# A change to a kernel

A Trainium2 kernel in raw Bass. Each change is traced through the code before it is run; then its result is given, and at the end why.

## The inputs

From the reference program:

~~~python
D_MODEL = 1024
BATCH = 1
SEQ = 256
DEPTH = 2
CTX_LEN = 256
GRID_W = 64
D_MIX = D_MODEL
DIFF_HEADS = 4
DIFF_HEAD_DIM = 32
DIFF_V_DIM = 2 * DIFF_HEAD_DIM
DIFF_WIDTH = DIFF_HEADS * DIFF_V_DIM
HGRN_HEADS = 4
HGRN_K = 128
HGRN_V = 128
HGRN_WIDTH = HGRN_HEADS * HGRN_V
HGRN_CHUNK = 32
SWA_Q_HEADS = 4
SWA_KV_HEADS = 2
SWA_GROUP = SWA_Q_HEADS // SWA_KV_HEADS
SWA_HEAD_DIM = 64
SWA_WIDTH = SWA_Q_HEADS * SWA_HEAD_DIM
WINDOW = 128
Q_BLOCK = 128
D_FF = 2816
N_EXPERTS = 8
TOP_K = 2
ROPE_BASE = 10000.0
NORM_EPS = 1e-6
IN_SIZES = (DIFF_WIDTH,) * 3 + (HGRN_WIDTH,) * 5 + (SWA_WIDTH, SWA_KV_HEADS * SWA_HEAD_DIM, SWA_KV_HEADS * SWA_HEAD_DIM)
D_IN = sum(IN_SIZES)
N_DENSE = (DEPTH + 1) // 2
N_MOE = DEPTH // 2
F32 = jnp.float32
kernel_name = 'hymba_style_diffusion_hybrid_trunk'
_drawn_inputs = setup_inputs
def setup_inputs(seed: int = 0) -> dict:
    key = jax.random.key(seed)
    ks = jax.random.split(key, 24)
    nrm = lambda k, shape, s: jax.random.normal(k, shape, F32) * s
    gain = lambda k, shape: 1.0 + 0.02 * jax.random.normal(k, shape, F32)
    return {
        'x': nrm(ks[0], (BATCH, SEQ, D_MODEL), 1.0),
        'c': nrm(ks[1], (BATCH, D_MODEL), 1.0),
        'ctx': nrm(ks[2], (BATCH, CTX_LEN, D_MODEL), 1.0),
        'c_ctx': nrm(ks[3], (D_MODEL,), 1.0),
        'ada_w': nrm(ks[4], (DEPTH, D_MODEL, 6 * D_MODEL), 0.5 * D_MODEL ** -0.5),
        'ada_b': nrm(ks[5], (DEPTH, 6 * D_MODEL), 0.02),
        'norm_mix_g': gain(ks[6], (DEPTH, D_MODEL)),
        'norm_ffn_g': gain(ks[7], (DEPTH, D_MODEL)),
        'w_in': nrm(ks[8], (DEPTH, D_MODEL, D_IN), D_MODEL ** -0.5),
        'w_out': nrm(ks[9], (DEPTH, D_MIX, D_MODEL), D_MIX ** -0.5),
        'diff_qk_norm_g': gain(ks[10], (DEPTH, 2, DIFF_HEAD_DIM)),
        'diff_lambda': nrm(ks[11], (DEPTH, 4, DIFF_HEAD_DIM), 0.1),
        'diff_subln_g': gain(ks[12], (DEPTH, DIFF_V_DIM)),
        'hgrn_lb_logits': nrm(ks[13], (2, DEPTH, HGRN_WIDTH), 0.5),
        'hgrn_norm_g': gain(ks[14], (DEPTH, HGRN_V)),
        'swa_qk_norm_g': gain(ks[15], (DEPTH, 2, SWA_HEAD_DIM)),
        'swa_sink': nrm(ks[16], (DEPTH, SWA_Q_HEADS), 0.5),
        'ffn_w1': nrm(ks[17], (N_DENSE, D_MODEL, D_FF), D_MODEL ** -0.5),
        'ffn_w3': nrm(ks[18], (N_DENSE, D_MODEL, D_FF), D_MODEL ** -0.5),
        'ffn_w2': nrm(ks[19], (N_DENSE, D_FF, D_MODEL), D_FF ** -0.5),
        'moe_router': nrm(ks[20], (N_MOE, D_MODEL, N_EXPERTS), D_MODEL ** -0.5),
        'moe_w1': nrm(ks[21], (N_MOE, N_EXPERTS, D_MODEL, D_FF), D_MODEL ** -0.5),
        'moe_w3': nrm(ks[22], (N_MOE, N_EXPERTS, D_MODEL, D_FF), D_MODEL ** -0.5),
        'moe_w2': nrm(ks[23], (N_MOE, N_EXPERTS, D_FF, D_MODEL), D_FF ** -0.5),
    }
def setup_inputs(seed=0):
    import zlib
    import numpy as np
    out = dict(_drawn_inputs(seed))
    spreads = {}
    factors = {'norm_mix_g': 6.389,
     'norm_ffn_g': 3.872,
     'diff_qk_norm_g': 8.0,
     'diff_lambda': 2.712,
     'diff_subln_g': 50.52,
     'hgrn_lb_logits': 8.0,
     'hgrn_norm_g': 6.904,
     'swa_qk_norm_g': 8.0,
     'swa_sink': 8.0}
    for name, (base, spread) in spreads.items():
        noise = np.random.default_rng([zlib.crc32(name.encode()), seed]).standard_normal(out[name].shape)
        drawn = base * np.exp(spread * noise) if base else spread * noise
        out[name] = jnp.asarray(drawn.astype(out[name].dtype))
    for name, factor in factors.items():
        out[name] = (out[name] * factor).astype(out[name].dtype)
    return out
~~~

## The kernel

This version passes the check below. Parts that the changes do not touch are left out, as marked.

~~~python
from contextlib import ExitStack
import math
import numpy as np
import concourse.bass as bass
import concourse.mybir as mybir
F32 = mybir.dt.float32
U8 = mybir.dt.uint8
BF16 = mybir.dt.bfloat16
I32 = mybir.dt.int32
ALU = mybir.AluOpType
ACT = mybir.ActivationFunctionType
AX = mybir.AxisListType
P = 128
D = 1024
KC = D // P
NT = 4
# ... lines 17 to 21 left out
N_EXP = 8
# ... lines 23 to 29 left out
K_ID, K_TRI, K_ONE, K_IOTA, K_C32, K_S32, K_C64, K_S64, K_SWA, K_REV, K_SELT, K_E12, K_SEL8 = range(13)
K_WIDTH = {K_ID: 128, K_TRI: 128, K_ONE: 128, K_IOTA: 128, K_C32: 64, K_S32: 64, K_C64: 128,
           K_S64: 128, K_SWA: 256, K_REV: 16, K_SELT: 256, K_E12: 24, K_SEL8: 8}
K_AT = {k: sum(K_WIDTH[j] for j in range(k)) for k in K_WIDTH}
K_ALL = sum(K_WIDTH.values())
def constants():
# ... lines 36 to 43 left out
    put(K_IOTA, np.broadcast_to(i, (P, P)))
    tok = np.arange(2 * P)
    row, col = tok // GRID_W, tok % GRID_W
    for dim, kc, ks in ((32, K_C32, K_S32), (64, K_C64, K_S64)):
# ... lines 48 to 50 left out
        for half, pos in enumerate((row, col)):
            ang = (pos.astype(np.float32)[:, None] * inv[None, :]).astype(np.float32).astype(np.float64)
            a = half * 2 * nf
# ... lines 54 to 56 left out
        put(kc, c.reshape(2, P, dim).transpose(1, 0, 2).reshape(P, 2 * dim))
# ... lines 58 to 84 left out
def trunk(nc, t):
    ctx = ExitStack()
    with ctx:
# ... lines 88 to 90 left out
        def S(name):
            if name not in sems:
                sems[name] = ctx.enter_context(nc.semaphore(name))
            return sems[name]
        X = sb("X", [P, NT, D])
        GATE = sb("GATE", [P, 2, 2, D])
# ... lines 97 to 113 left out
        ROUT = sb("ROUT", [P, KC, N_EXP])
# ... lines 115 to 117 left out
        def B(i):
            return PS[:, i, :]
        def kc(name, w=None):
            return K[:, K_AT[name]:K_AT[name] + (w or K_WIDTH[name])]
        ident = kc(K_ID)
        def A(at, *shape):
            n = int(np.prod(shape))
            a = int(at * 256)
            v = ARENA[:, a:a + n]
            names = "abcde"[:len(shape)]
            if len(shape) == 1:
                return v
            return v.rearrange(f"p ({' '.join(names)}) -> p {' '.join(names)}", **dict(zip(names[1:], shape[1:])))
        ST = [A(0, NH, 512), A(8, NH, 512)]
# ... lines 132 to 134 left out
        FG = [A(56, NH, 512), A(64, NH, 512)]
        TB = [A(108, 1024), A(112, 1024)]
        SST = A(56, 3, 2, NH, P)
        KDT = A(68, 2, NH, P)
        V = A(72, NT, 512)
        G = A(80, NT, 512)
        AQK = A(88, NT, 512)
# ... lines 142 to 148 stand in the diff
        TMP2 = A(116, NT, 512)
        QKT = A(108, 4, 512)
        CT = A(116, 3, 512)
        AST = A(122, 6, 32, 2)
        EX = A(24, 4, 2, 512)
        AT = A(124, 2, 512)
        SQ = A(124, NT, 256)
        SQJ = A(40, NT, 512)
# ... lines 157 to 162 left out
        def parts(at, kib, *shape):
            v = ARENA[:, 256 * at:256 * (at + kib)].bitcast(BF16).rearrange(
# ... lines 165 to 173 left out
        in_layer0 = {
            "proj_mm": 8 * NT, "proj_act": 5 * NT, "proj_dve": 3 * NT,
            "qk_sq": 2, "qk_ss": 2, "qk_ms": 2, "qk_rstd": 2, "qk_x": 1 + NT, "qk_gained": 4, "qk_turned": 12,
            "qk_rotated": 4,
            "s_kt": 6, "s_kd": 6, "s_kv": 6, "s_st": 6 * NH, "s_o": NT, "s_sq": NT * NH, "t_tp": 7,
            "t_act": 4, "t_dve": 3, "dp_x": NT, "o_gated": 2 * NT,
            "o_added": 2 * NT, "out_mm": 2 * NT}
# ... lines 181 to 183 left out
        for step in ("s", "mx", "nb", "exp", "r", "ratio", "p", "pt", "at", "pv", "o"):
            in_layer0["a_" + step] = 2 * NH * NT
# ... lines 186 to 195 left out
        def rows_of(v):
            return v.rearrange("p k n -> p (k n)").rearrange("p (c n) -> p c n", n=D)
        def item(key, place, pieces, used, split=False, part=lambda v: v):
            loads[place] += 16 * len(pieces)
            it = dict(place=place, full=loads[place], raw=part(RAW_AT[place]),
                      place_free=sorted({free[b] for b in BLOCKS[place] if b in free}),
                      loads=[(ada_view(RAW_AT[place]) if where == "ada" else
                              RAW_AT[place][:, :, where] if where else rows_of(part(RAW_AT[place])), src)
                             for where, src in pieces])
# ... lines 205 to 221 left out
        def proj_units(L):
            out = []
            lat = LAT_TILES if L == DEPTH - 1 else range(NT)
            for key, kind, c0, w, eng in (
# ... lines 226 to 229 left out
                for u in (lat if key == "bg" else range(4)):
                    out.append((key, u, kind, c0, w, eng))
# ... lines 232 to 234 left out
        def ada_item(L, j, place):
            i, kk = divmod(j, 4)
            src = t["ada_w"][L].rearrange("(k p) n -> p k n", p=P)[:, 2 * kk:2 * kk + 2, 2048 * i:2048 * i + 2048]
            item(("ada", L, j), place, [("ada", src)], ("ada_mm", 12 * L + j + 1))
# ... lines 239 to 247 left out
        for L in range(DEPTH):
# ... lines 249 to 252 left out
            for g, key in enumerate(dict.fromkeys(u[0] for u in units)):
                c0, w = next((u[3], u[4]) for u in units if u[0] == key)
# ... lines 255 to 259 left out
                else:
                    pieces = [(slice(0, w), cols(t["w_in"][L], c0, w))]
# ... lines 262 to 265 left out
            n_out = NT if L == 0 else 2
            for h in range(2):
                for half in range(2):
                    item(("out", L, h, half), f"H{half}",
                         [(slice(0, 512), cols(t["w_out"][L], 512 * h, 512)[:, 4 * half:4 * half + 4, :])],
                         ("out_half", 2 * L + h + 1) if half == 0 else ("out_mm", since(L, "out_mm") + n_out * (h + 1)),
                         split=True)
            if L == 0:
                for key in FFN_LOADS:
# ... lines 275 to 278 left out
                    elif key[0] == "w2":
                        rows = min(4 * P, D_FF - 4 * P * n)
                        src = t["ffn_w2"][0][4 * P * n:4 * P * n + rows, :].rearrange("(c p) n -> p c n", p=P)
                        item(key, place, [(None, src)], ("ffn_y_mm", n + 1), split=True,
# ... lines 283 to 297 left out
        def dve_split(dve, key):
            it = items[key]
            dve.wait_ge(S("split_hi"), it["number"])
            dve.tensor_tensor(it["lo"], it["raw"], it["hi"], ALU.subtract).then_inc(S("split_lo"), 1)
# ... lines 302 to 309 left out
        def stage_end(eng, me):
            eng.drain().then_inc(S(f"{me}_stage_done"), 1)
            stage_count[me] += 1
            for other in ENG:
                if other != me:
                    eng.wait_ge(S(f"{other}_stage_done"), stage_count[me])
        def rng(L):
            return (0, 1) if L < DEPTH - 1 else (1,)
        def tiles(L):
            return range(NT) if L < DEPTH - 1 else LAT_TILES
        block = ctx.enter_context(nc.Block())
        ADA_ACC = 7
        def ada_steps(L, i):
# ... lines 323 to 325 left out
            return turned + [("gate", 2 * (i - 1) + half, r) for half in range(2) for r in rng(L)]
# ... lines 327 to 329 left out
        for L in range(DEPTH):
# ... lines 331 to 335 left out
        def pe_ada_mm(pe, L, j):
# ... lines 337 to 348 left out
            if kk == 3:
                if i == 0:
                    pe.wait_ge(S("adab_loaded"), 16 * (L + 1))
                for g in range(4):
                    at = K_AT[K_E12] + 2 * (4 * i + g)
                    mm = pe.matmul(ps[32 * g:32 * g + 2, :], K[0:12, at:at + 2], ADAB[L][0:12, :], start=False, stop=True)
# ... lines 355 to 360 left out
        def pe_ada_spread(pe, L, i, step):
# ... lines 362 to 367 left out
            if kind == "turned":
                for c in range(4):
                    mm = pe.matmul(B(b)[:, 8 * c:8 * c + 8], MROW[L][:, P * c:P * c + P], kc(K_SEL8), start=True, stop=True)
# ... lines 371 to 375 left out
        def dve_ada_cp(dve, L, i, step):
# ... lines 377 to 379 left out
            if kind == "gate":
                half = g % 2
                dve.tensor_copy(gate(L, i - 1, r)[:, 512 * half:512 * half + 512], B(b)).then_inc(S("ada_cp"), 1)
                return
            src = B(b)[:, 0:32].rearrange("p (c m h r) -> p m h c r", c=4, m=2, h=2)
            for m in {0: (0, 1), 1: (3,), 2: (4,)}[i]:
                ins = dve.tensor_copy(MT[:, L, m, :, :].rearrange("p (h c) r -> p h c r", h=2), src[:, m % 2])
# ... lines 387 to 392 left out
        def norm_tiles(L, which):
            return list(range(NT)) if which == 0 else list(tiles(L))
        def act_norm(act, L, which):
# ... lines 396 to 398 left out
            for x in tt:
                if v == 0 and x % 2 == 0:
                    act.wait_ge(S("ctx_loaded" if x == 0 else "x_loaded"), 16)
                act.activation(A(0, D), X[:, x, :], ACT.Square,
# ... lines 403 to 415 left out
        def pool_norm(pool, L, which):
# ... lines 417 to 421 left out
            pool.tensor_scalar(STAT[:, 1, a:b], STAT[:, 0, a:b], 1.0 / D, EPS, ALU.mult, ALU.add).then_inc(S(n + "ms"), 1)
# ... lines 423 to 443 left out
        def pe_norm(pe, L, which):
# ... lines 445 to 447 left out
            for k in range(KC):
# ... lines 449 to 452 left out
                for x in tt:
                    mm = pe.transpose(B(k % 4)[:, P * x:P * x + P], XN[:, x, P * k:P * k + P], ident)
                mm.then_inc(S(n + "tp"), 1)
        FIRST = 6 * NT
        FILL_BANKS = (7, 6)
        def proj_places(L):
            seen = {"act": 0, "dve": 0}
            for n, (key, u, kind, c0, w, eng) in enumerate(proj_units(L)):
# ... lines 461 to 467 left out
        for i, at in ((1, (6, 6, 6, 7, 7)), (2, (16, 16, 17, 17, 18))):
            for step in range(5):
                ADA_IN_PROJ.setdefault(at[step], []).append(("spread", i, step))
# ... lines 471 to 496 left out
        def pe_proj_fill(pe, L, step):
            j, k = divmod(step, KC)
            if k == 0:
                key, u, kind, w, eng, bank, i = list(proj_places(L))[FIRST + j]
                if key == "bi" and u == 0 or key == "bg" and u == proj_units(L)[-1][1] - (NT if L == 0 else 2) + 1:
# ... lines 502 to 519 left out
        def act_proj_first(act, L):
            if L == 0:
                act_ada_row(act, 0, 1)
            for n in range(2 * NT, 5 * NT):
                if L == 0 and n == 3 * NT:
# ... lines 525 to 531 left out
        def dve_proj_first(dve, L):
            for n in range(2 * NT):
# ... lines 534 to 545 left out
            for n in range(5 * NT, 6 * NT):
                dve_proj_one(dve, L, n)
        def dve_qk(dve, L):
# ... lines 549 to 551 left out
            dve.wait_ge(S("proj_dve"), since(L, "proj_dve") + 2 * NT)
# ... lines 553 to 560 left out
            for x in range(NT):
                v = CQKV[:, x, 0:384].rearrange("p (g d) -> p g d", d=64)
                dve.tensor_tensor(v, v, bc(STAT[:, 2, 64 + 6 * x:70 + 6 * x], 2, 64), ALU.mult).then_inc(S(n + "x"), 1)
            dve.wait_ge(S(n + "x"), since(L, n + "x") + 1 + NT)
            for j in range(2):
                v = AQK[:, :, 256 * j:256 * j + 256].rearrange("p a (g d) -> p a g d", d=32)
                g = bc(bc(QKG[:, L, j, :], 1, 8), 1, NT)
                dve.tensor_tensor(v, v, g, ALU.mult).then_inc(S(n + "gained"), 1)
            for j, (a, b) in enumerate(((0, 256), (256, 384))):
                v = CQKV[:, :, a:b].rearrange("p a (g d) -> p a g d", d=64)
                g = bc(bc(SQKG[:, L, j, :], 1, (b - a) // 64), 1, NT)
                dve.tensor_tensor(v, v, g, ALU.mult).then_inc(S(n + "gained"), 1)
        def pool_qk(pool, L):
# ... lines 574 to 581 left out
            for x in LAT_TILES:
                for src, dim, g, kcos, ksin in ((AQK[:, x, :], 32, 16, K_C32, K_S32),
                                                (CQKV[:, x, 0:384], 64, 6, K_C64, K_S64)):
                    c = kc(kcos)[:, dim * (x - 2):dim * (x - 1)]
                    s = kc(ksin)[:, dim * (x - 2):dim * (x - 1)]
                    nf = dim // 4
                    w = g * dim
                    v = src.rearrange("p (g d) -> p g d", d=dim)
                    turned = TMP2[:, x, 0:w].rearrange("p (g h b f) -> p g h b f", h=2, b=2, f=nf)
                    halves = src.rearrange("p (g h b f) -> p g h b f", h=2, b=2, f=nf)
# ... lines 592 to 599 left out
                    pool.tensor_tensor(src, TMP[:, x, 0:w], TMP2[:, x, 0:w], ALU.add).then_inc(S(n + "rotated"), 1)
# ... lines 601 to 646 left out
        def dve_take(dve, L, d, n_level):
# ... lines 648 to 651 left out
            if n_level < 0:
                for h in range(NH):
                    src = B(4 * d + h)[:, a:].rearrange("p (x t) -> p x t", t=P)
                    dst = ST[d][:, h, a:].rearrange("p (x t) -> p x t", t=P)
                    ins = dve.tensor_tensor(dst, src, bc(ident, 1, nt), ALU.mult)
            else:
                for h in range(NH):
                    src = B(4 * d + h)[:, a:].rearrange("p (x t) -> p x t", t=P)
                    dst = ST[d][:, h, a:].rearrange("p (x t) -> p x t", t=P)
                    dve.wait_ge(S(n + "taken"), since(L, n + "taken") + n_level + 1)
                    ins = dve.copy_predicated(dst, bc(M8[:, d, n_level, :], 1, nt), src)
# ... lines 663 to 688 left out
        def pe_states(pe, L):
            n = "s_"
            for i in range(3):
                b0 = 4 * (i % 2)
                for d in range(2):
                    x = ORDER[d][i]
                    for h in range(NH):
                        mm = pe.transpose(B(b0 + d)[:, P * h:P * h + P], KE[d][:, h, P * x:P * x + P], ident)
                    mm.then_inc(S(n + "kt"), 1)
                for d in range(2):
# ... lines 699 to 702 left out
                    for h in range(NH):
                        mm = pe.matmul(B(b0 + 2 + d)[:, P * h:P * h + P], KDT[:, d, h, :], V[:, x, P * h:P * h + P],
# ... lines 705 to 736 left out
        def dve_states(dve, L):
# ... lines 738 to 740 left out
            for i in range(3):
                for d in range(2):
# ... lines 743 to 746 left out
                    for h in range(NH):
# ... lines 748 to 750 left out
                        else:
                            total = TB[d][:, NT * h + x:NT * h + x + 1]
# ... lines 753 to 756 left out
            for j, x in enumerate(tiles(L)):
                for h in range(NH):
                    c = slice(P * h, P * h + P)
                    dve.scalar_tensor_tensor(out=MIXB[:, x, c], in0=B(j)[:, c], scalar=STAT[:, 2, 48 + NH * j + h:49 + NH * j + h],
# ... lines 761 to 799 left out
        def pe_qkt(pe, L):
            n = "t_"
            pe.wait_ge(S("qk_rotated"), since(L, "qk_rotated") + 4)
            pe.wait_ge(S("proj_act"), since(L, "proj_act") + 3 * NT)
            pe.wait_ge(S("proj_dve"), since(L, "proj_dve") + 3 * NT)
            if L == 0:
                pe.wait_ge(S("ada_cp"), ada_end(0, 2))
            for b in range(7):
                for x in range(NT):
                    src = AQK[:, x, P * b:P * b + P] if b < 4 else CQKV[:, x, P * (b - 4):P * (b - 3)]
                    mm = pe.transpose(B(b)[:, P * x:P * x + P], src, ident)
# ... lines 811 to 822 left out
        def pe_att(pe, L):
# ... lines 824 to 828 left out
            for s in range(len(us) + 3):
                if s < len(us):
# ... lines 831 to 834 left out
                    if kind == "D":
# ... lines 836 to 840 left out
                    else:
# ... lines 842 to 844 left out
                        if lat:
                            o = 384 if x == 2 else 256
                            mm = pe.matmul(B(2 * (s % 2))[:, o:o + P], ident, kc(K_SWA)[:, P * (x - 2):P * (x - 1)],
# ... lines 848 to 851 left out
                if 2 <= s < len(us) + 2:
                    u = s - 2
                    pe.wait_ge(S(n + "p"), since(L, n + "p") + u + 1)
                    if u >= 1:
                        pe.wait_ge(S(n + "at"), since(L, n + "at") + u)
                    for k in range(keys(us[u][2]) // P):
                        mm = pe.transpose(B(4)[:, P * k:P * k + P], EX[:, u % 4, 0, P * k:P * k + P], ident)
                    mm.then_inc(S(n + "pt"), 1)
                if s >= 3:
                    u = s - 3
                    kind, h, x = us[u]
                    pe.wait_ge(S(n + "at"), since(L, n + "at") + u + 1)
# ... lines 864 to 866 left out
                    for k in range(nk):
                        v = AV[:, k, 64 * h:64 * h + 64] if kind == "D" else CQKV[:, k, 384 + 64 * (h // 2):448 + 64 * (h // 2)]
                        mm = pe.matmul(B(5)[:, 0:64], AT[:, u % 2, P * k:P * k + P], v, start=k == 0, stop=k == nk - 1)
                    mm.then_inc(S(n + "pv"), 1)
        def act_att(act, L):
            n, us = "a_", units(L)
            act_proj_one(act, L, FIRST)
            for s in range(len(us) + 3):
                if s < len(us):
# ... lines 876 to 880 left out
                    if kind == "D":
# ... lines 882 to 893 left out
                if 2 <= s < len(us) + 2:
# ... lines 895 to 899 left out
                    act.activation(AT[:, u % 2, 0:nk], B(4)[:, 0:nk], ACT.Copy).then_inc(S(n + "at"), 1)
            act_proj_one(act, L, len(proj_units(L)) - 1)
        def dve_att(dve, L):
            n, us = "a_", units(L)
            for s in range(len(us) + 4):
                if s >= 4:
# ... lines 906 to 908 left out
                    c = (0 if kind == "D" else 256) + 64 * h
                    dve.tensor_scalar(MIXAC[:, x, c:c + 64], B(5)[:, 0:64], AST[:, 4, u, 0:1], None,
                                      ALU.mult).then_inc(S(n + "o"), 1)
                if s < len(us):
# ... lines 913 to 915 left out
                    if kind == "D":
# ... lines 917 to 926 left out
                if 1 <= s <= len(us):
# ... lines 928 to 931 left out
                    if kind == "D":
# ... lines 933 to 946 left out
        def mix_block(x, k):
            if k in (2, 3, 4, 5):
                return MIXB[:, x, P * (k - 2):P * (k - 1)]
            c = P * k if k < 2 else P * (k - 4)
            return MIXAC[:, x, c:c + P]
        def pe_out(pe, L):
            n, ts = "o_", list(tiles(L))
            for k in range(KC):
                if k >= 4:
                    pe.wait_ge(S(n + "mt_lo"), KC * L + k - 3)
                for x in ts:
                    mm = pe.transpose(B(k % 4)[:, P * x:P * x + P], mix_block(x, k), ident)
                mm.then_inc(S(n + "tp"), 1)
            pe.wait_ge(S(n + "mt_lo"), KC * L + KC)
            for h in range(2):
                for half in range(2):
                    hi, lo = pe_parts(pe, ("out", L, h, half))
                    for i, x in enumerate(ts):
                        for j in range(KC // 2):
                            k = 4 * half + j
# ... lines 967 to 969 left out
                        if half == 1:
                            mm.then_inc(S("out_mm"), 1)
                    if half == 0:
                        mm.then_inc(S("out_half"), 1)
        def act_out(act, L):
            n, a = "o_", P * tiles(L)[0]
            for half in range(2):
                act_split(act, ("out", L, 0, half))
# ... lines 978 to 980 left out
            for half in range(2):
                act_split(act, ("out", L, 1, half))
        def dve_out(dve, L):
            n, ts = "o_", list(tiles(L))
            a = P * ts[0]
            for half in range(2):
                dve_split(dve, ("out", L, 0, half))
            for k in range(KC):
                dve.wait_ge(S(n + "mt_hi"), KC * L + k + 1)
                dve.tensor_tensor(MTL[:, k, a:], B(k % 4)[:, a:], MTH[:, k, a:],
                                  ALU.subtract).then_inc(S(n + "mt_lo"), 1)
            for half in range(2):
                dve_split(dve, ("out", L, 1, half))
# ... lines 994 to 1003 left out
        def pe_ffn(pe):
            pending = []
            for key in FFN_ITEMS:
# ... lines 1007 to 1010 left out
                elif key[0] == "w2":
# ... lines 1012 to 1016 left out
                    for c in range(4 * key[1], min(4 * key[1] + 4, FC)):
                        if c == 0 or c >= 20:
                            pe.wait_ge(S("ffn_lo"), FC - 2 if c == 0 else c + 1)
                        for x in range(NT):
                            for n, (a, w) in enumerate(((ACTH, hi), (ACTH, lo), (ACTL, hi))):
                                for h in range(2):
                                    at = D * (c - 4 * key[1]) + 512 * h
                                    mm = pe.matmul(B(2 * x + h), a[:, c, P * x:P * x + P], w[:, at:at + 512],
                                                   start=c == 0 and n == 0, stop=c == FC - 1 and n == 2)
                    mm.then_inc(S("ffn_y_mm"), 1)
                else:
                    b0, sem, ev = (0, "ffn_u_mm", "ffn_u") if key[0] == "w1" else (3, "ffn_v_mm", "ffn_act")
                    hi, lo, number = items[key]["hi"], items[key]["lo"], items[key]["number"]
                    pe.wait_ge(S("split_hi"), number)
                    for c in range(FT[key[1]][1] // P):
# ... lines 1032 to 1034 left out
                        for w in (hi, lo):
                            if c == 0 and w is lo:
                                pe.wait_ge(S("split_lo"), number)
                            for k in range(KC):
                                if i == 0 and key[0] == "w1" and w is hi:
                                    pe.wait_ge(S("in_lo"), k + 1)
                                for x in (HTH, HTL) if w is hi else (HTH,):
                                    mm = pe.matmul(B(b0 + i % 3), w[:, k, P * c:P * c + P], x[:, k, :],
# ... lines 1043 to 1068 left out
        def dve_ffn(dve):
            for k in range(KC):
                dve.wait_ge(S("in_hi"), k + 1)
                dve.tensor_tensor(HTL[:, k, :], HT[:, k, :], HTH[:, k, :], ALU.subtract).then_inc(S("in_lo"), 1)
            pending = None
            for key in FFN_ITEMS:
# ... lines 1075 to 1079 left out
                else:
# ... lines 1081 to 1086 left out
                    if key[0] == "w3":
# ... lines 1088 to 1093 left out
                        for i in chunks:
                            dve.wait_ge(S("ffn_hi"), i + 1)
                            dve.tensor_tensor(ACTL[:, i, :], UT[:, i % 4, :], ACTH[:, i, :],
                                              ALU.subtract).then_inc(S("ffn_lo"), 1)
            dve.wait_ge(S("ffn_y_mm"), 6)
            for i in range(8):
                x, h = i // 2, i % 2
                dve.tensor_tensor(FTMP[:, i, :], B(i), gate(0, 1, x // 2)[:, 512 * h:512 * h + 512],
                                  ALU.mult).then_inc(S("ffn_gated"), 1)
            for i in range(8):
                x, c = i // 2, slice(512 * (i % 2), 512 * (i % 2) + 512)
                dve.wait_ge(S("ffn_gated"), i + 1)
                dve.tensor_tensor(X[:, x, c], X[:, x, c], FTMP[:, i, :], ALU.add)
# ... lines 1107 to 1121 stand in the diff
        XLP = GATE[:, 1, :, :].rearrange("p a n -> p (a n)").bitcast(BF16).rearrange("p (h x n) -> p h x n", h=2, x=2)
        XLH, XLL = XLP[:, 0], XLP[:, 1]
        YE = GATE[:, 0, 1, :]
        Y = X[:, 0:2, :]
        RT = A(16, 9, 2, N_EXP)
        RV = A(17, 8, 2)
        NROUNDS = 3
        NIT = NROUNDS * N_EXP + 1
        POS = sb("POS", [P, 2, NIT])
        GT = MOLD[:, 1408:1408 + 8 * NIT].bitcast(F32).rearrange("p (x n) -> p x n", x=2)
        CNT = MOLD[:, 1776:1792].bitcast(F32)
        NROUND = sb("NROUND", [P, 1], I32)
        def pe_route(pe):
# ... lines 1135 to 1139 left out
            for x in range(2):
                for k in range(KC):
                    mm = pe.transpose(B(4 + 2 * x + k // 4)[:, P * (k % 4):P * (k % 4) + P],
                                      HT[:, k, 256 + P * x:384 + P * x], ident)
            mm.then_inc(S("r_rows"), 1)
            pe.wait_ge(S("r_sel"), 1)
            one, tri = kc(K_ONE), kc(K_TRI)
# ... lines 1147 to 1151 left out
        def dve_route(dve):
# ... lines 1153 to 1158 left out
            lg, rev = RT[:, 0, :, :], kc(K_REV).rearrange("p (x e) -> p x e", e=8)
# ... lines 1160 to 1169 left out
            then(dve.tensor_tensor(RV[:, 4, :], RV[:, 1, :], RV[:, 0, :], ALU.subtract))
# ... lines 1171 to 1177 left out
            then(dve.memset(POS[:, :, NROUNDS * N_EXP:NIT], -1.0))
            for c in range(NROUNDS):
                then(dve.tensor_tensor(GT[:, :, N_EXP * c:N_EXP * c + N_EXP], RT[:, 5, :, :], RT[:, 6, :, :], ALU.add))
# ... lines 1181 to 1184 left out
            for c in range(NROUNDS):
                then(dve.tensor_scalar(POS[:, :, N_EXP * c:N_EXP * c + N_EXP], RT[:, 7, :, :], -1.0 - SLOTS * c, None, ALU.add))
            then(dve.tensor_reduce(CNT[:, 0:1], B(1)[:, 16:24], AX.X, ALU.max))
            then(dve.tensor_scalar(CNT[:, 1:2], CNT[:, 0:1], float(SLOTS), 1.0, ALU.is_gt, ALU.add))
            then(dve.tensor_scalar(CNT[:, 2:3], CNT[:, 0:1], float(2 * SLOTS), None, ALU.is_gt))
            then(dve.tensor_tensor(CNT[:, 3:4], CNT[:, 1:2], CNT[:, 2:3], ALU.add))
            then(dve.tensor_copy(NROUND[:, :], CNT[:, 3:4]))
            dve.wait_ge(S("r_high"), 4)
            for j in range(4):
                x, c = j // 2, slice(512 * (j % 2), 512 * (j % 2) + 512)
                dve.tensor_tensor(XLL[:, x, c], B(4 + j), XLH[:, x, c], ALU.subtract)
# ... lines 1196 to 1204 left out
        UBANK, VBANK, YBANK, GBANK, TBANK = 0, 3, 6, 0, 2
        GROUPS = [(0, 4), (4, 8), (8, HB)]
        YBLOCKS = [(3 * j, 3 * j + 3) for j in range(6)] + [(18, 20), (20, 22)]
        USED, FULL = 20, 12
        def uv_bank(bank0, b):
            return B(bank0 + b // 4)[:, SLOTS * (b % 4):SLOTS * (b % 4) + SLOTS]
        def rounds(eng, body):
            n = eng.value_load(NROUND[0:1, 0:1], min_val=1, max_val=NROUNDS)
            with eng.Fori(0, n) as c:
                with eng.Fori(0, N_EXP) as e:
                    body(c * N_EXP + e, e)
        def piece_words(q):
            return 2 * HALF if q < 16 else D * (YBLOCKS[q - 16][1] - YBLOCKS[q - 16][0])
        def sp_slot_free(sp, i, q):
            if q < 8:
                sp.wait_ge(S("m_used"), USED * i + 13 + q)
            elif q % 4 == 3:
                sp.wait_ge(S("m_full"), FULL * i + 3 * (q // 4 - 1))
            else:
# ... lines 1224 to 1230 stand in the diff
                    if q < 16:
                        half, k = q // 8, 2 * (q % 4)
                        w = t["moe_w3" if q % 8 >= 4 else "moe_w1"][0, bass.ds(e, 1), P * k:P * k + 2 * P,
                                                                   HALF * half:HALF * half + HALF]
                        src = w.rearrange("a (k p) n -> p (a k) n", p=P)
                        dst = RAW[q % NSLOT][:, 0:2 * HALF].rearrange("p (k n) -> p k n", k=2)
                    else:
                        c0, c1 = YBLOCKS[q - 16]
                        w = t["moe_w2"][0, bass.ds(e, 1), P * c0:P * c1, :]
                        src = w.rearrange("a (c p) n -> p (a c) n", p=P)
                        dst = RAW[q % NSLOT][:, 0:D * (c1 - c0)].rearrange("p (c n) -> p c n", n=D)
                    sp.dma_start(dst, src).then_inc(S(f"m_raw{q % NSLOT}"), 16)
            rounds(sp, body)
        def pe_gather(pe, i):
            pe.wait_ge(S("m_onehot"), 2 * i + 2)
            for k in range(KC):
                for n, (part, x) in enumerate(((XLH, 0), (XLH, 1), (XLL, 0), (XLL, 1))):
                    mm = pe.matmul(B(GBANK + k // 4)[:, SLOTS * (k % 4):SLOTS * (k % 4) + SLOTS],
                                   part[:, x, P * k:P * k + P], PH[:, x, :], start=n == 0, stop=n == 3)
                if k % 4 == 3:
                    mm.then_inc(S("m_gathered"), 1)
        def pe_scatter(pe, x):
            for h in range(2):
# ... lines 1254 to 1260 stand in the diff
                    pe.matmul(B(YBANK + h)[0:SLOTS, a:a + 256], PT[:, 0, 0:SLOTS], flat, start=True, stop=True)
            pe_gather(pe, 0)
        def pe_moe(pe):
            def uv_piece(i, q, bank0):
                pe.wait_ge(S("m_lo"), NPIECE * i + q + 1)
                hi, lo = WHI[q % NSLOT], WLO[q % NSLOT]
                for n in range(2):
                    k = 2 * (q % 4) + n
                    for b in range(HB):
                        out, f = uv_bank(bank0, b), HALF * n + P * b
                        pe.matmul(out, hi[:, f:f + P], HEH[:, k, :], start=k == 0 and b % 4 == 0, stop=False,
                                  skip_group_check=True)
                        pe.matmul(out, hi[:, f:f + P], HEL[:, k, :], start=False, stop=False, skip_group_check=True)
                        mm = pe.matmul(out, lo[:, f:f + P], HEH[:, k, :], start=False, stop=k == KC - 1,
                                       skip_group_check=True)
                        if k == KC - 1 and b in (3, 7, HB - 1):
                            mm.then_inc(S("m_full"), 1)
                if q % 4 < 3:
                    mm.then_inc(S("m_used"), 1)
            def y_piece(i, q):
                pe.wait_ge(S("m_lo"), NPIECE * i + q + 1)
                hi, lo = WHI[q % NSLOT], WLO[q % NSLOT]
                c0, c1 = YBLOCKS[q - 16]
                for c in range(c0, c1):
# ... lines 1285 to 1291 stand in the diff
                            mm = pe.matmul(B(YBANK + h)[0:SLOTS, :], x, y[:, at:at + 512], start=c == 0 and n == 0,
                                           stop=c == FC - 1 and n == 2)
                mm.then_inc(S("m_used"), 1)
            def body(i, e):
                pe.wait_ge(S("m_he_lo"), 2 * i + 2)
                pe.wait_ge(S("m_pt"), i + 1)
                for q in range(4):
                    uv_piece(i, q, UBANK)
                    if q == 1:
                        pe.wait_ge(S("m_ye"), 2 * i + 2)
                        pe_scatter(pe, 0)
                    if q == 3:
                        pe.wait_ge(S("m_added"), 4 * i + 2)
                        pe_scatter(pe, 1)
                for q in range(4, 8):
                    uv_piece(i, q, VBANK)
                pe.wait_ge(S("m_u"), 6 * i + 3)
                for q in range(8, 12):
                    uv_piece(i, q, UBANK)
                pe.wait_ge(S("m_hidden"), 6 * i + 3)
                for q in range(12, 16):
                    uv_piece(i, q, VBANK)
                pe.wait_ge(S("m_added"), 4 * i + 4)
                for q in (16, 17):
                    y_piece(i, q)
# ... lines 1317 to 1323 stand in the diff
                    y_piece(i, q)
            rounds(pe, body)
        def act_tokens(act, i):
            for h in range(2):
                act.wait_ge(S("m_gathered"), 2 * i + h + 1)
                act.activation(HEH[:, 4 * h:4 * h + 4, :], B(GBANK + h)[:, 0:4 * SLOTS].rearrange("p (k s) -> p k s", s=SLOTS),
                               ACT.Copy).then_inc(S("m_he_hi"), 1)
        def dve_tokens(dve, i):
            for h in range(2):
                dve.wait_ge(S("m_he_hi"), 2 * i + h + 1)
                dve.tensor_tensor(HEL[:, 4 * h:4 * h + 4, :], B(GBANK + h)[:, 0:4 * SLOTS].rearrange("p (k s) -> p k s", s=SLOTS),
                                  HEH[:, 4 * h:4 * h + 4, :], ALU.subtract).then_inc(S("m_he_lo"), 1)
        def dve_onehot(dve, i):
            for x in range(2):
                dve.tensor_scalar(PH[:, x, :], kc(K_IOTA, SLOTS), POS[:, x, bass.ds(i, 1)], None,
                                  ALU.is_equal).then_inc(S("m_onehot"), 1)
        def act_output(act):
            for h in range(2):
                act.activation(YE[0:SLOTS, 512 * h:512 * h + 512], B(YBANK + h)[0:SLOTS, :], ACT.Copy).then_inc(S("m_ye"), 1)
# ... lines 1343 to 1349 stand in the diff
                dve.wait_ge(S("m_scattered"), count + h + 1)
                v = Y[:, x, 512 * h:512 * h + 512]
                dve.tensor_tensor(v, B(YBANK + h), v, ALU.add).then_inc(S("m_added"), 1)
        def dve_hidden(dve, i, half):
# ... lines 1354 to 1363 stand in the diff
                act_output(act)
                act_silu_u(act, i, 0)
                act_silu_u(act, i, 1)
                act_tokens(act, i + 1)
            rounds(act, body)
            act.drain()
            n = act.value_load(NROUND[0:1, 0:1], min_val=1, max_val=NROUNDS)
            act.wait_ge(S("m_used"), n * (USED * N_EXP) + USED)
            act_output(act)
        def dve_moe(dve):
            def body(i, e):
                for q in range(NPIECE):
                    n = piece_words(q)
                    dve.wait_ge(S(f"m_raw{q % NSLOT}"), 16 * (3 * i + q // NSLOT + 1))
                    dve.tensor_tensor(WLO[q % NSLOT][:, 0:n], RAW[q % NSLOT][:, 0:n], WHI[q % NSLOT][:, 0:n],
                                      ALU.subtract).then_inc(S("m_lo"), 1)
                    if q == 3:
                        dve_add(dve, 0, 4 * i)
                    if q == 6:
                        dve_add(dve, 1, 4 * i + 2)
                    if q == 9:
                        dve_hidden(dve, i, 0)
                    if q == 12:
# ... lines 1387 to 1393 stand in the diff
                    if q == 20:
                        dve.wait_ge(S("m_gt"), i + 1)
                        dve.tensor_copy(PT[0:SLOTS, :, :], B(TBANK)[0:SLOTS, 0:256].rearrange(
                            "p (a b) -> p a b", b=P)).then_inc(S("m_pt"), 1)
                        dve_tokens(dve, i + 1)
            rounds(dve, body)
        def pe_moe_last(pe):
            for x in range(2):
                for h in range(2):
                    pe.matmul(B(4 + 2 * x + h), PT[0:SLOTS, x, :], YE[0:SLOTS, 512 * h:512 * h + 512], start=True, stop=True)
# ... lines 1404 to 1408 left out
        def dve_last(dve):
            dve.tensor_tensor(Y, Y, gate(1, 1, 1).unsqueeze(1).to_broadcast([P, 2, D]), ALU.mult).then_inc(S("y_gated"), 1)
# ... lines 1411 to 1426 left out
        def pe_rows(pe):
            pe.wait_ge(S("rows_loaded"), 16 * len(ROW_LOADS))
            pe.transpose(B(ROWS_BANK)[:, 0:64], ROWS[0:64, :], ident[0:64, 0:64]).then_inc(S("rows_turned"), 1)
        def dve_setup(dve):
# ... lines 1431 to 1445 left out
            then(dve.tensor_tensor(LBT[:, 1, :, :], l0, LBT[:, 0, :, :], ALU.subtract))
            dve.tensor_tensor(LBT[:, 2, :, :], l1, LBT[:, 0, :, :], ALU.subtract).then_inc(S("lb_ready"), 1)
# ... lines 1448 to 1451 left out
            dve.sem_inc(S("lam_ready"), 1)
# ... lines 1453 to 1458 left out
            then(dve.tensor_tensor(LBT[:, 4, :, :], LBT[:, 2, :, :], LBT[:, 1, :, :], ALU.subtract))
            then(dve.tensor_scalar(LBT[:, 5, :, :], LBT[:, 4, :, :], -1.0, 1.0, ALU.mult, ALU.add))
            for L in range(DEPTH):
                lam_init = 0.8 - 0.6 * math.exp(-0.3 * L)
                then(dve.tensor_tensor(LAM[:, L, 4:5], LAM[:, L, 3:4], LAM[:, L, 2:3], ALU.subtract))
# ... lines 1464 to 1467 left out
        def act_load(act):
            for dst, src in SMALL:
                act.dma_start(dst, src, allow_slow_non_contiguous=True).then_inc(S("small_loaded"), 16)
        def act_silu_c(act):
            act.wait_ge(S("filled"), 1)
            act.wait_ge(S("vecs_copied"), 1)
            act.activation(SC[:, :, 0:2], B(ROWS_BANK)[:, 0:16].rearrange("p (r k) -> p k r", r=2),
                           ACT.Silu).then_inc(S("sc_ready"), 1)
        def act_setup(act):
            act.wait_ge(S("lb_ready"), 1)
            act.wait_ge(S("lam_ready"), 1)
# ... lines 1479 to 1485 stand in the diff
                sp.dma_start(ROWS[r0:r1, :], src).then_inc(S("rows_loaded"), 16)
            sp.dma_start(K[:, :], t["consts"]).then_inc(S("consts_loaded"), 16)
            sp.dma_start(X[:, 0:2, :], t["ctx"][0].rearrange("(a p) n -> p a n", p=P)).then_inc(S("ctx_loaded"), 16)
            sp.dma_start(X[:, 2:4, :], t["x"][0].rearrange("(a p) n -> p a n", p=P)).then_inc(S("x_loaded"), 16)
            for key, it in items.items():
                if key[0] == "ada" and key[2] == 0:
                    L = key[1]
                    if L == 1:
                        for other in ENG:
                            sp.wait_ge(S(f"{other}_stage_done"), FFN_STAGE)
                    sp.dma_start(ADAB[L][0:12, :], t["ada_b"][L].rearrange("(a n) -> a n", n=512)).then_inc(
                        S("adab_loaded"), 16)
                for sem, value in it["place_free"]:
                    sp.wait_ge(S(sem), value)
                for dst, src in it["loads"]:
                    sp.dma_start(dst, src).then_inc(S(f"ring_full_{it['place']}"), 16)
            sp_moe(sp)
            sp.wait_ge(S("x_done"), 1)
            sp.dma_start(t["out"][0].rearrange("(a p) n -> p a n", p=P), X[:, 2:4, :]).then_inc(S("stored"), 16)
            sp.wait_ge(S("stored"), 16)
        @block.tensor
        def _(pe):
            pe.wait_ge(S("consts_loaded"), 16)
            pe_rows(pe)
            pe.wait_ge(S("sc_ready"), 1)
            for j in range(4):
                pe_ada_mm(pe, 0, j)
# ... lines 1513 to 1518 stand in the diff
                    pe_ffn(pe)
                else:
                    pe.wait_ge(S("norm_ht_act"), 28)
                    pe.wait_ge(S("norm_ht_dve"), 28)
                    pe_route(pe)
                stage_end(pe, "pe")
# ... lines 1525 to 1531 left out
        def _(act):
            act_load(act)
            act_silu_c(act)
            for L in range(DEPTH):
                for stage in (lambda e, l: act_norm(e, l, 0), act_mix, None, act_states, act_out):
                    if stage:
                        stage(act, L)
# ... lines 1539 to 1551 left out
        def _(pool):
            for L in range(DEPTH):
                for stage in (lambda e, l: pool_norm(e, l, 0), pool_qk, pool_levels, pool_states, None):
                    if stage:
                        stage(pool, L)
# ... lines 1557 to 1562 left out
        def _(dve):
# ... lines 1564 to 1581 left out
            dve.sem_inc(S("m_pt"), 1)
# ... lines 1583 to 1590 left out
_INS = ['x', 'c', 'ctx', 'c_ctx', 'ada_w', 'ada_b', 'norm_mix_g', 'norm_ffn_g', 'w_in', 'w_out',
        'diff_qk_norm_g', 'diff_lambda', 'diff_subln_g', 'hgrn_lb_logits', 'hgrn_norm_g',
        'swa_qk_norm_g', 'swa_sink', 'ffn_w1', 'ffn_w3', 'ffn_w2', 'moe_router', 'moe_w1', 'moe_w3', 'moe_w2']
def kernel(**inputs):
# ... lines 1595 to 1603 left out
    t["out"] = nc.dram_tensor("out_x", (1, 256, D), F32, kind="ExternalOutput").ap()
# ... lines 1605 to 1607 left out
~~~

## The check

Each version is built for the chip and then run in the instruction-level simulator with its race detector on. The run must end, and the outputs must be finite and agree with the reference within bounds. A version can fail by a data race, a semaphore race, a deadlock, NaN or inf, wrong values, a read of memory that it has not written, or a refusal by the build. The simulator fills memory that was never written with NaN and refuses most reads of bytes that still belong to an earlier tile.

## Change 1, to the kernel above

~~~diff
--- before.py
+++ after.py
@@ -142,7 +142,7 @@
         AV = A(96, NT, 256)
         CQKV = A(100, NT, 512)
         MIXAC = A(88, NT, 512)
-        MIXB = A(116, NT, 512)
+        MIXB = A(16, NT, 512)
         XN = A(24, NT, D)
         HT = A(0, KC, 512)
         TMP = A(108, NT, 512)
@@ -1107,15 +1107,15 @@
         SLOTS = 96
         NPIECE, NSLOT = 24, 8
         HALF, HB = D_FF // 2, FC // 2
-        RAW = [A(12 * s, 3 * D) for s in range(NSLOT)]
+        RAW = [A(at, 3 * D) for at in (40, 52, 64, 76, 96, 108, 0, 12)]
+        EARLY = 6
         WHI = [v.bitcast(BF16).rearrange("p (n two) -> p n two", two=2)[:, :, 1] for v in RAW]
-        WLO = [A(96 + 6 * s, 3 * D // 2).bitcast(BF16) for s in range(NSLOT)]
-        UA = A(144, 2, HB * SLOTS)
-        AEH = UA.bitcast(BF16).rearrange("p a (n two) -> p a n two", two=2)[:, :, :, 1]
-        AEL = A(152.5, HB * SLOTS).bitcast(BF16).rearrange("p (a n) -> p a n", a=2)
-        HE = A(157, KC * SLOTS).bitcast(BF16).rearrange("p (k h s) -> p k h s", k=KC, h=2)
-        HEH, HEL = HE[:, :, 0, :], HE[:, :, 1, :]
-        PG = A(160, 2, SLOTS)
+        WLO = [A(at, 3 * D // 2).bitcast(BF16) for at in (24, 30, 88, 120, 126, 132, 138, 144)]
+        UA = [A(150, HB * SLOTS), A(154.125, HB * SLOTS)]
+        AEH = [v.bitcast(BF16).rearrange("p (n two) -> p n two", two=2)[:, :, 1] for v in UA]
+        AEL = [A(158.25, HB * SLOTS // 2).bitcast(BF16), A(36, HB * SLOTS // 2).bitcast(BF16)]
+        HEH, HEL = [A(at, KC * SLOTS // 2).bitcast(BF16).rearrange("p (k s) -> p k s", k=KC) for at in (38.0625, 94)]
+        PG = [A(39.5625, SLOTS), A(95.5, SLOTS)]
         MOLD = M8[:, :, :, :].rearrange("p a b c -> p (a b c)")
         PT = MOLD[:, 0:1024].bitcast(F32).rearrange("p (x s) -> p x s", x=2)
         PH = MOLD[:, 1024:1408].bitcast(BF16).rearrange("p (x s) -> p x s", x=2)
@@ -1224,7 +1224,7 @@
                 sp.wait_ge(S("m_used"), USED * i + USED + 3 * (q // 4 - 2) + q % 4 + 1)
         def sp_moe(sp):
             for other in ENG:
-                sp.wait_ge(S(f"{other}_stage_done"), MOE_STAGE)
+                sp.wait_ge(S(f"{other}_stage_done"), EARLY_STAGE)
             def body(i, e):
                 for q in range(NPIECE):
                     sp_slot_free(sp, i, q)
@@ -1254,7 +1254,7 @@
                 pe.matmul(B(YBANK + h), PT[0:SLOTS, x, :], YE[0:SLOTS, 512 * h:512 * h + 512], start=True,
                           stop=True).then_inc(S("m_scattered"), 1)
         def pe_moe_first(pe):
-            pe.sem_inc(S("m_used"), USED)
+            pe.sem_inc(S("m_used"), NSLOT - EARLY)
             flat = PT.rearrange("p x s -> p (x s)")
             for h in range(2):
                 for a in (0, 256):
@@ -1285,7 +1285,7 @@
                     if c in (0, HB):
                         pe.wait_ge(S("m_ae_lo"), 2 * i + c // HB + 1)
                     half, s0 = c // HB, SLOTS * (c % HB)
-                    ah, al = AEH[:, half, s0:s0 + SLOTS], AEL[:, half, s0:s0 + SLOTS]
+                    ah, al = AEH[half][:, s0:s0 + SLOTS], AEL[half][:, s0:s0 + SLOTS]
                     for h in range(2):
                         at = D * (c - c0) + 512 * h
                         for n, (x, y) in enumerate(((ah, hi), (ah, lo), (al, hi))):
@@ -1317,7 +1317,7 @@
                 pe.wait_ge(S("m_u"), 6 * i + 6)
                 pe.wait_ge(S("m_gated"), 2 * i + 2)
                 for x in range(2):
-                    mm = pe.transpose(B(TBANK)[0:SLOTS, P * x:P * x + P], PG[:, x, :], ident)
+                    mm = pe.transpose(B(TBANK)[0:SLOTS, P * x:P * x + P], PG[x], ident)
                 mm.then_inc(S("m_gt"), 1)
                 pe_gather(pe, i + 1)
                 for q in range(18, NPIECE):
@@ -1343,7 +1343,7 @@
         def act_silu_u(act, i, half):
             for n, (b0, b1) in enumerate(GROUPS):
                 act.wait_ge(S("m_full"), FULL * i + 6 * half + n + 1)
-                act.activation(UA[:, half, SLOTS * b0:SLOTS * b1], B(UBANK + n)[:, 0:SLOTS * (b1 - b0)],
+                act.activation(UA[half][:, SLOTS * b0:SLOTS * b1], B(UBANK + n)[:, 0:SLOTS * (b1 - b0)],
                                ACT.Silu).then_inc(S("m_u"), 1)
         def dve_add(dve, x, count):
             for h in range(2):
@@ -1354,10 +1354,10 @@
             for n, (b0, b1) in enumerate(GROUPS):
                 dve.wait_ge(S("m_full"), FULL * i + 6 * half + 3 + n + 1)
                 dve.wait_ge(S("m_u"), 6 * i + 3 * half + n + 1)
-                v = UA[:, half, SLOTS * b0:SLOTS * b1]
+                v = UA[half][:, SLOTS * b0:SLOTS * b1]
                 dve.tensor_tensor(v, B(VBANK + n)[:, 0:SLOTS * (b1 - b0)], v, ALU.mult).then_inc(S("m_hidden"), 1)
             dve.wait_ge(S("m_hidden"), 6 * i + 3 * half + 3)
-            dve.tensor_tensor(AEL[:, half, :], UA[:, half, :], AEH[:, half, :], ALU.subtract).then_inc(S("m_ae_lo"), 1)
+            dve.tensor_tensor(AEL[half], UA[half], AEH[half], ALU.subtract).then_inc(S("m_ae_lo"), 1)
         def act_moe(act):
             def body(i, e):
                 act.wait_ge(S("m_used"), USED * i + USED)
@@ -1387,7 +1387,7 @@
                         dve_onehot(dve, i + 1)
                         dve.wait_ge(S("m_added"), 4 * i + 4)
                         for x in range(2):
-                            dve.tensor_scalar(PG[:, x, :], kc(K_IOTA, SLOTS), POS[:, x, bass.ds(i, 1)], GT[:, x, bass.ds(i, 1)],
+                            dve.tensor_scalar(PG[x], kc(K_IOTA, SLOTS), POS[:, x, bass.ds(i, 1)], GT[:, x, bass.ds(i, 1)],
                                               ALU.is_equal, ALU.mult).then_inc(S("m_gated"), 1)
                     if q == 17:
                         dve_hidden(dve, i, 1)
@@ -1479,7 +1479,7 @@
             act.activation(LAM[:, :, 2:4], LAM[:, :, 0:2], ACT.Exp)
             act.activation(LBT[:, 1:3, :, :], LBT[:, 1:3, :, :], ACT.Exp).then_inc(S("setup_exp"), 1)
         FFN_STAGE = 5
-        MOE_STAGE = 12
+        EARLY_STAGE = 10
         @block.sync
         def _(sp):
             for r0, r1, src in ROW_LOADS:
@@ -1513,6 +1513,8 @@
             for L in range(DEPTH):
                 for stage in (lambda e, l: pe_norm(e, l, 0), pe_mix, pe_levels, pe_states, pe_out):
                     stage(pe, L)
+                    if L == 1 and stage == pe_states:
+                        pe.sem_inc(S("m_used"), USED - NSLOT + EARLY)
                     stage_end(pe, "pe")
                 pe_norm(pe, L, 1)
                 if L == 0:
~~~

### Trace

1. The diff, in order.
- `MIXB` moves from KiB 116 to KiB 16 of `ARENA`.
- `RAW` becomes eight 12 KiB slots at 40, 52, 64, 76, 96, 108, 0, 12, and `EARLY = 6` is new.
- `WLO`, `UA`, `AEH`, `AEL`, `HEH`, `HEL` and `PG` get new places, several as lists.
- `sp_moe` waits for `EARLY_STAGE` instead of `MOE_STAGE`.
- `pe_moe_first` increments `m_used` by `NSLOT - EARLY` instead of `USED`.
- `y_piece`, the PG transpose, `act_silu_u`, `dve_hidden` and the PG write use the lists.
- `MOE_STAGE = 12` becomes `EARLY_STAGE = 10`.
- PE adds `sem_inc(S("m_used"), USED - NSLOT + EARLY)` before the end of the layer 1 states stage.

2. The MoE layout, with `A(at)` counting 256 words per KiB.
- `RAW`: 40-88 (four slots), 96-120 (two), 0-24 (two).
- `WLO`, 6 KiB each: 24-36, 88-94, 120-150.
- `UA`: 11*96 = 1056 words = 4.125 KiB each, so 150-154.125 and 154.125-158.25.
- `AEL`: 528 words = 2.0625 KiB each, so 158.25-160.3125 and 36-38.0625.
- `HEH` 38.0625-39.5625, `HEL` 94-95.5, 1.5 KiB each.
- `PG`, 0.375 KiB each: 39.5625-39.9375 and 95.5-95.875.

No two ranges meet. The old top was 160 + 0.75 = 160.75 KiB and the new one is 160.3125, so the arena needs no growth. All starts times 256 are whole words.

3. Are the views still the same shapes? `AEH[half]` is the upper bf16 half of 1056 words, and `[:, s0:s0 + SLOTS]` has 96 columns for s0 up to 960. `AEL[half]` is 1056 bf16. `HEH[:, 4 * h:4 * h + 4, :]` is [128, 4, 96], and `PG[x]` is [128, 96], which `ident` turns into 96 rows of `TBANK`. Engines and dtypes are unchanged, so the operands stay legal.

4. Stage numbers. `stage_end` raises each engine's count by one. Layer 0 has norm, mix, levels, states, out (1 to 5) and the FFN stage (6). Layer 1 has norm 7, mix 8, levels 9, states 10, out 11, and norm plus route 12. `EARLY_STAGE = 10` therefore lets SP pass after states, while out and route are still to come.

5. `m_used` at the first trip. PE adds 20 - 8 + 6 = 18 before its stage 10 completion. `sp_slot_free` asks for 13 + q: 13 to 18 for q = 0..5, which pass. Pieces 6 and 7 ask for 19 and 20, and these need the 2 from `pe_moe_first`. The total is 20 as before. At q = 8 the wait is 20 + 0 + 0 + 1 = 21, met by piece 0. At q = 11 it is `m_full` 3, the end of piece 3.

6. A later trip, i = 1: q = 0 waits for 33, which is 20 + 12 pieces counted in the first sixteen + piece 16. The last trip keeps the same period of 20, and `act_moe` ends with `n * (USED * N_EXP) + USED`. All increments come from PE, so the split start value opens no new meeting of a wait by another source.

7. Do the six early slots meet live data of stages 11 and 12? `MIXAC` at 88-96, the new `MIXB` at 16-24, `XN` at 24-40, `HT` at 0-16 and `RT`/`RV` from 16 are outside 40-88 and 96-120. `V`, `G`, `SST`, `KDT` belong to states or earlier. The places of `MTH`, `MTL`, the staging of `w_out` and the output of the `o_gated` steps are left out, so this cannot be closed for them.

8. Does `MIXB` at 16-24 overwrite something states still reads? `ST` ends at 16 and `EX` starts at 24. What lines 132 to 134 place in between is left out, as is the wait ahead of the `scalar_tensor_tensor` in `dve_states`. No finding can be drawn here.

9. What else did SP read once past the old wait? `sp_moe` now is: waits for stage 10, then `rounds(sp, body)`. The first line of `rounds` is `n = eng.value_load(NROUND[0:1, 0:1], min_val=1, max_val=NROUNDS)`. This load stands before both `Fori` loops, hence before any `sp_slot_free`. Who has written `NROUND` by then?

10. `NROUND = sb("NROUND", [P, 1], I32)` is its own tensor. The only printed write is in `dve_route`: `then(dve.tensor_copy(NROUND[:, :], CNT[:, 3:4]))`. It depends on the logits and on the count in `B(1)[:, 16:24]`, so it belongs to stage 12. The old wait for all engines at 12 put that copy and DVE's drain before SP's load. The new wait at 10 does not. The waits for 13 + q on `m_used` come after the load, and up to 18 are satisfied without route.

11. Could SP reach that load late by itself? Before `sp_moe` it walks `items`. The last layer 1 ones are ("out", 1, 1, half), reusing H0 and H1. H0 and H1 are each freed by `split_lo` of ("out", 1, 0, half), from stage 11. These hold SP to the start of out, not to route. After them remain the out matmuls, the whole second norm, the logits, the top-2 selection and the position counts, on other engines. SP needs only a register load. The read therefore comes ahead of the write in any ordinary timing, and no semaphore orders the pair.

12. The value read. Unless an unseen setup line fills `NROUND`, its four bytes were never written when SP loads them. The loop bound of SP would be the fill pattern, while PE, ACT and DVE load the real number after stage 12. Even if something had filled it, the read and DVE's later write would be an unordered pair.

13. Remaining places. The slot 6 and 7 loads (KiB 0-24, over `HT` and `RT`) wait for PE's extra 2. PE's `stage_end` after `pe_route` waits for all engines at 12; the call of `pe_moe_first` is left out, but its `PT` matmuls belong after it. `PG` is rewritten after `m_added` 4i + 4 as before.

14. Weighing. The counts and the new layout hold. The moved wait also guarded `NROUND`, and SP now loads it a stage and more before its writer. The first thing met should be that load of unwritten bytes. The data race on `NROUND` is the same fault seen later, when DVE writes, and is the second candidate. The forecast is a refused read of memory never written.

Verdict before the run: it reads memory that it has not written, or goes out of bounds (chance of passing: 4 in 100).

### Result

The version read memory that it had not written, or went out of bounds.

~~~text
RuntimeError: Attempt to read data for sbuf tensor NROUND (id: 26) accessed memory that's uninitialized
~~~

## Trying a fix

Step 9 found this fault: the uninitialized `NROUND` in the message is SP's `value_load` in `rounds`, released by `EARLY_STAGE` 10 instead of 12. A repair must issue the six early pieces before the load, restore its stage 12 wait, and not issue them twice.

~~~diff
--- before.py
+++ after.py
@@ -1226,6 +1226,6 @@
             for other in ENG:
                 sp.wait_ge(S(f"{other}_stage_done"), EARLY_STAGE)
-            def body(i, e):
-                for q in range(NPIECE):
+            def load(i, e, pieces):
+                for q in pieces:
                     sp_slot_free(sp, i, q)
                     if q < 16:
@@ -1241,5 +1241,17 @@
                         dst = RAW[q % NSLOT][:, 0:D * (c1 - c0)].rearrange("p (c n) -> p c n", n=D)
                     sp.dma_start(dst, src).then_inc(S(f"m_raw{q % NSLOT}"), 16)
-            rounds(sp, body)
+            load(0, 0, range(EARLY))
+            for other in ENG:
+                sp.wait_ge(S(f"{other}_stage_done"), MOE_STAGE)
+            n = sp.value_load(NROUND[0:1, 0:1], min_val=1, max_val=NROUNDS)
+            with sp.Fori(0, n) as c:
+                with sp.Fori(0, N_EXP - 1) as e:
+                    load(c * N_EXP + e, e, range(EARLY, NPIECE))
+                    load(c * N_EXP + e + 1, e + 1, range(EARLY))
+                load(c * N_EXP + (N_EXP - 1), N_EXP - 1, range(EARLY, NPIECE))
+                load(c * N_EXP + N_EXP, 0, range(EARLY))
+            n = sp.value_load(NROUND[0:1, 0:1], min_val=1, max_val=NROUNDS)
+            for q in range(EARLY):
+                sp.wait_ge(S(f"m_raw{q}"), n * (48 * N_EXP) + 16)
         def pe_gather(pe, i):
             pe.wait_ge(S("m_onehot"), 2 * i + 2)
@@ -1481,4 +1493,5 @@
         FFN_STAGE = 5
         EARLY_STAGE = 10
+        MOE_STAGE = 12
         @block.sync
         def _(sp):
~~~

SP reads `NROUND` only after stage 12, and the piece order is unchanged. The last round loads six spare pieces; their slots are free at `m_used` 13 to 18 past the final trip, and SP waits for 384n + 16 on each `m_raw`. New risks are the index `e + 1` and that spare traffic. Early slots over the left-out `MTH`, `MTL` or gated outputs may be a hidden second fault. A pass is likelier than not. Chance of passing: 77 in 100.

The patched version passed the check.

The run confirms that nothing else in the check fails; it was not run on a chip. The patch cures the fault and keeps the six early loads. Its cost is spare traffic: six unused loads at the end, and SP's wait for them before the output store, a wait no run tested alone. The text before the patch overstates "must [...] restore its stage 12 wait": any wait ordered after the `tensor_copy` into `NROUND` serves. Step 9 only asked the question; steps 10 to 12 answered it.

## Why change 1 failed

The rule is in the code: a loop bound held in SBUF must be written before an engine loads it. Before the change, the one wait for all engines protected both the slots and that bound.

A chip would be harmed as well (not run): the page "Trainium Architecture — The Big Picture" of the Trainium skill says that engines are independent and that unsynchronised access to the same memory is a hazard. SP could take a stale loop count that differs from the others'.

The trace in hindsight. Steps 9 and 10 decided it, and step 11 rightly showed that the leftover item waits reach only into out. The counts hold on recount: 20 - 8 + 6 = 18, 33 = 20 + 12 + 1, and a layout top of 160.3125 KiB. The message settles step 12's open condition: nothing had filled `NROUND`. Steps 7 and 8 were left open on unprinted lines; the patched version keeps that layout, so the simulator found no fault there. Step 13's placing of `pe_moe_first` rested on a left-out call. The race named second in steps 12 and 14 is the same pair, and the patched version orders it by the stage 12 wait before the load.

To carry over. When a stage wait is moved earlier to start prefetching, list everything that engine reads after it, loop bounds loaded from SBUF included, and find for each the wait that still follows its writer.
